# A change to a kernel

A Trainium2 kernel in Tile. Each change is traced through the code before it is run; then its result is given, and at the end why.

## The inputs

From the reference program:

~~~python
D_MODEL = 1024
BATCH = 1
SEQ = 2048
DEPTH = 1
N_META = 16
D_MIX = D_MODEL
GLA_HEADS = 4
GLA_DK = D_MIX // 4 // GLA_HEADS
GLA_DV = D_MIX // 2 // GLA_HEADS
GLA_RANK = 16
GLA_TAU = 16.0
GLA_CHUNK = 64
GLA_PAD = GLA_CHUNK - N_META
SWA_HEADS = 8
SWA_KV_HEADS = 2
SWA_GROUP = SWA_HEADS // SWA_KV_HEADS
SWA_HD = D_MIX // 2 // SWA_HEADS
SWA_WINDOW = 128
SWA_BLOCK = 128
ROPE_DIM = SWA_HD // 4
ROPE_THETA = 500000.0
D_FF = 4 * D_MODEL
EPS = 1e-5
IN_SIZES = (GLA_HEADS * GLA_DK,
            GLA_HEADS * GLA_DK,
            GLA_HEADS * GLA_DV,
            GLA_HEADS * GLA_DV,
            GLA_RANK,
            SWA_HEADS * SWA_HD,
            SWA_KV_HEADS * SWA_HD,
            SWA_KV_HEADS * SWA_HD)
D_IN = sum(IN_SIZES)
kernel_name = "hybrid_gla_swa_sink_meta_layer"
_drawn_inputs = setup_inputs
def setup_inputs(seed: int = 0) -> dict:
    key = jax.random.key(seed)
    ks = jax.random.split(key, 14)
    f32 = jnp.float32
    nrm = lambda k, shape, s: jax.random.normal(k, shape, f32) * s
    return {
        "x": nrm(ks[0], (BATCH, SEQ, D_MODEL), 1.0),
        "meta_tokens": nrm(ks[1], (N_META, D_MODEL), 1.0),
        "norm_mix_w": 1.0 + nrm(ks[2], (DEPTH, D_MODEL), 0.02),
        "w_in": nrm(ks[3], (DEPTH, D_MODEL, D_IN), D_MODEL ** -0.5),
        "w_gate_up": nrm(ks[4], (DEPTH, GLA_RANK, GLA_HEADS * GLA_DK), GLA_RANK ** -0.5),
        "b_gate": nrm(ks[5], (DEPTH, GLA_HEADS * GLA_DK), 0.1),
        "gla_norm_w": 1.0 + nrm(ks[6], (DEPTH, GLA_DV), 0.02),
        "sinks": nrm(ks[7], (DEPTH, SWA_HEADS), 1.0),
        "w_out": nrm(ks[8], (DEPTH, D_MIX, D_MODEL), D_MIX ** -0.5),
        "norm_ff_w": 1.0 + nrm(ks[9], (DEPTH, D_MODEL), 0.02),
        "w_ff1": nrm(ks[10], (DEPTH, D_MODEL, D_FF), D_MODEL ** -0.5),
        "w_ff2": nrm(ks[11], (DEPTH, D_FF, D_MODEL), D_FF ** -0.5),
        "final_norm_w": 1.0 + nrm(ks[12], (D_MODEL,), 0.02),
    }
def setup_inputs(seed=0):
    import zlib
    import numpy as np
    out = dict(_drawn_inputs(seed))
    spreads = {}
    factors = {'norm_mix_w': 3.112,
     'b_gate': 2.82,
     'gla_norm_w': 6.356,
     'sinks': 64.0,
     'norm_ff_w': 10.108,
     'final_norm_w': 8.265}
    for name, (base, spread) in spreads.items():
        noise = np.random.default_rng([zlib.crc32(name.encode()), seed]).standard_normal(out[name].shape)
        drawn = base * np.exp(spread * noise) if base else spread * noise
        out[name] = __import__('jax').numpy.asarray(drawn.astype(out[name].dtype))
    for name, factor in factors.items():
        out[name] = (out[name] * factor).astype(out[name].dtype)
    return out
~~~

## The kernel

This version passes the check below.

~~~python
import math
import numpy as np
import concourse.bass as bass
import concourse.tile as tile
from concourse import mybir
F32 = mybir.dt.float32
F32R = mybir.dt.float32r
U32 = mybir.dt.uint32
AF = mybir.ActivationFunctionType
ALU = mybir.AluOpType
PSUM = bass.MemoryType.PSUM
DRAM = bass.MemoryType.DRAM
P = 128
D = 1024
L = 2048
KT = 8
NM = 16
NB = 512
TB = L // NB
HALF = 1024
FF = 4096
EPS = 1e-5
VC = 656
VH = 328
LEVELS = (64, 32, 16, 8, 4, 2, 1)
F_SK, F_SQ, F_Q, F_K, F_R = 0, 1, 5, 7, 9
NFEAT = 13
class Layer:
    def __init__(self, tc, a, out):
        self.tc, self.nc, self.a, self.out = tc, tc.nc, a, out
    def consts(self, cp):
        nc, a = self.nc, self.a
        t = cp.tile([P, 35], F32, name="vecs", tag="vecs")
        nc.sync.dma_start(out=t, in_=a["vecs"])
        self.nmix, self.nff, self.nfin = t[:, 0:8], t[:, 8:16], t[:, 16:24]
        self.sinks, self.hsel, self.gn = t[:, 24:32], t[:, 32:34], t[:, 34:35]
        self.ones = cp.tile([P, P], F32, name="ones", tag="ones")
        nc.vector.memset(self.ones, 1.0)
        self.eps = cp.tile([P, 1], F32, name="eps", tag="eps")
        nc.vector.memset(self.eps, EPS)
        self.cp = cp
    def more_consts(self):
        nc, a, cp = self.nc, self.a, self.cp
        t = cp.tile([P, 576], F32, name="tabs", tag="tabs")
        nc.sync.dma_start(out=t, in_=a["tabs"])
        self.ident, self.smask = t[:, 0:P], t[:, P:544]
        self.csm = t[:, 544:576].rearrange("p (a n) -> p a n", a=2)
        self.lmask = cp.tile([P, len(LEVELS), 64], U32, name="lmask", tag="lmask")
        nc.sync.dma_start(out=self.lmask, in_=a["lmask"])
        self.wg = cp.tile([17, 256], F32, name="wg", tag="wg")
        nc.sync.dma_start(out=self.wg, in_=a["wg"])
        self.nsink = cp.tile([P, 8], F32, name="nsink", tag="nsink")
        nc.vector.tensor_scalar(self.nsink, self.sinks, -1.0, None, ALU.mult)
    def rsqrt(self, pool, src, n, scale, out, parts=P):
        nc = self.nc
        y = pool.tile([P, NB], F32, name="ny", tag="nt", bufs=2)[:parts, :n]
        t = pool.tile([P, NB], F32, name="nt", tag="nt", bufs=2)[:parts, :n]
        nc.scalar.activation(y, src, AF.Ln, bias=self.eps[:parts], scale=scale)
        nc.scalar.activation(y, y, AF.Exp, scale=-0.5)
        nc.vector.scalar_tensor_tensor(t, src, EPS / scale, y, ALU.add, ALU.mult)
        nc.vector.scalar_tensor_tensor(t, t, -0.5 * scale, y, ALU.mult, ALU.mult)
        nc.vector.scalar_tensor_tensor(out, t, 1.5, y, ALU.add, ALU.mult)
    def sumsq_add(self, src, acc, kt, n=NB, parts=P):
        nc = self.nc
        if kt == 0:
            nc.scalar.activation(acc, src, AF.Square)
        else:
            s = self.np_.tile([P, NB], F32, name="sq", tag="sq", bufs=2)[:parts, :n]
            nc.scalar.activation(s, src, AF.Square)
            nc.gpsimd.tensor_tensor(acc, acc, s, ALU.add)
    def rstd_bc(self, acc, n=NB):
        nc = self.nc
        ps = self.pd.tile([P, NB], F32, name="psn", tag="d")[:, :n]
        nc.tensor.matmul(ps, lhsT=self.ones, rhs=acc, start=True, stop=True)
        rb = self.np_.tile([P, NB], F32, name="rb", tag="rb", bufs=3)[:, :n]
        self.rsqrt(self.np_, ps, n, 1.0 / D, rb)
        return rb
    def rstd_tok(self, accs, n, out):
        nc = self.nc
        m = len(accs)
        ps = self.pd.tile([P, NB], F32, name="psn", tag="d")[:n, :m]
        for j, acc in enumerate(accs):
            nc.tensor.matmul(ps[:, j : j + 1], lhsT=acc, rhs=self.ones[:, :1], start=True, stop=True)
        self.rsqrt(self.np_, ps, m, 1.0 / D, out, parts=n)
    def split_w(self, src, n=1024, eng=None):
        nc, wp = self.nc, self.wp
        raw = wp.tile([P, 1024], F32, name="raw", tag="raw")[:, :n]
        nc.sync.dma_start(out=raw, in_=src)
        wh = wp.tile([P, 1024], F32R, name="wh", tag="wh")[:, :n]
        wl = wp.tile([P, 1024], F32R, name="wl", tag="wl")[:, :n]
        nc.scalar.activation(wh, raw, AF.Copy)
        (eng or nc.gpsimd).tensor_tensor(wl, raw, wh.bitcast(F32), ALU.subtract)
        return wh, wl
    def act(self, name, dt=F32R):
        return self.ap_.tile([P, NB], dt, name=name, tag="act")
    def split_scaled(self, src, w, hl):
        nc = self.nc
        h, l = hl
        nc.scalar.activation(h, src, AF.Copy, scale=w)
        nc.vector.scalar_tensor_tensor(l, src, w, h.bitcast(F32), ALU.mult, ALU.subtract)
    def mm3(self, ps, wh, wl, ah, al, first, last):
        nc = self.nc
        nc.tensor.matmul(ps, lhsT=wh, rhs=ah, start=first, stop=False)
        nc.tensor.matmul(ps, lhsT=wl, rhs=ah, start=False, stop=False)
        nc.tensor.matmul(ps, lhsT=wh, rhs=al, start=False, stop=last)
    def product(self, w, act, nk=KT, k0=0):
        wh, wl = w
        ps = self.pd.tile([P, NB], F32, name="psd", tag="d")
        for k in range(nk):
            c = slice((k0 + k) * P, (k0 + k + 1) * P)
            self.mm3(ps, wh[:, c], wl[:, c], *act(k), k == 0, k == nk - 1)
            if k % 4 == 3 and k != nk - 1:
                yield
        return ps
    def meta_prep(self, cp):
        nc = self.nc
        self.m_sk = cp.tile([P, NM], F32, name="m_sk", tag="m_sk")
        self.m_k = cp.tile([P, 2, NM], F32, name="m_k", tag="m_k")
        self.m_v = cp.tile([NM, VC], F32, name="m_v", tag="m_v")
        xm = cp.tile([P, KT, NM], F32, name="xm", tag="xm")
        nc.sync.dma_start(out=xm, in_=self.a["meta"])
        acc = cp.tile([P, NM], F32, name="macc", tag="macc")
        self.um = []
        for kt in range(KT):
            h = cp.tile([P, NM], F32R, name=f"umh{kt}", tag=f"umh{kt}")
            l = cp.tile([P, NM], F32R, name=f"uml{kt}", tag=f"uml{kt}")
            self.split_scaled(xm[:, kt, :], self.nmix[:, kt : kt + 1], (h, l))
            self.sumsq_add(xm[:, kt, :], acc, kt, NM)
            self.um.append((h, l))
        self.rbm = cp.tile([P, NM], F32, name="rbm", tag="rbm")
        nc.vector.tensor_copy(self.rbm, self.rstd_bc(acc, NM))
        self.rtm = cp.tile([NM, 1], F32, name="rtm", tag="rtm")
        self.rstd_tok([acc], NM, self.rtm)
    def rope(self, sp, raw, cs, n):
        nc = self.nc
        sw = sp.tile([P, NB], F32, name="sw", tag="sw", bufs=1)[:, :n]
        nc.vector.stream_shuffle(sw, raw, [(q + 8) % 16 if q < 16 else q for q in range(32)])
        nc.gpsimd.tensor_tensor(sw, sw, cs[:, 1, :], ALU.mult)
        nc.gpsimd.tensor_tensor(raw, raw, cs[:, 0, :], ALU.mult)
        nc.gpsimd.tensor_tensor(raw, raw, sw, ALU.add)
    def in_prep(self, blk):
        nc, a = self.nc, self.a
        acc = self.np_.tile([P, NB], F32, name="acc", tag="acc", bufs=2)
        row = []
        for kt in range(0, KT, 2):
            x = self.wp.tile([P, 1024], F32, name="x", tag="raw")
            nc.sync.dma_start(out=x, in_=a["x"][blk, :, kt : kt + 2, :].rearrange("p k c -> p (k c)"))
            for k in range(2):
                xk = x[:, k * NB : (k + 1) * NB]
                hl = self.act("uh"), self.act("ul")
                self.split_scaled(xk, self.nmix[:, kt + k : kt + k + 1], hl)
                self.sumsq_add(xk, acc, kt + k)
                row.append(hl)
        return row, acc
    def in_proj(self, hf, sp):
        nc, a = self.nc, self.a
        u, rb, accs, cs = [], [], [], []
        def prep(nb):
            row, acc = self.in_prep(2 * hf + nb)
            u.append(row)
            accs.append(acc)
        def weights(f, eng=None):
            return self.split_w(a["wf"][f].rearrange("p k c -> p (k c)"), eng=eng)
        def evac(f, nb, ps):
            st = sp.tile([P, NB], F32, name="st", tag="st", bufs=3)
            if F_Q <= f < F_K:
                nc.vector.scalar_tensor_tensor(st, ps, 0.125, rb[nb], ALU.mult, ALU.mult)
            else:
                nc.vector.tensor_tensor(st, ps, rb[nb], ALU.mult)
            if f < F_Q:
                self.rope(sp, st, cs[nb], NB)
            nc.sync.dma_start(out=self.feat[2 * hf + nb, :, f, :], in_=st)
        def meta_features(f, w):
            wh, wl = w
            ps = self.pd.tile([P, NB], F32, name="psd", tag="d")[:, :NM]
            for kt in range(KT):
                c = slice(kt * P, (kt + 1) * P)
                self.mm3(ps, wh[:, c], wl[:, c], *self.um[kt], kt == 0, kt == KT - 1)
            dst = self.m_sk if f == F_SK else self.m_k[:, f - F_K, :]
            nc.vector.tensor_tensor(dst, ps, self.rbm, ALU.mult)
            if f == F_SK:
                self.rope(sp, dst, self.csm, NM)
        def features(f):
            w = weights(f)
            for nb in range(2):
                ps = yield from self.product(w, lambda k: u[nb][k])
                evac(f, nb, ps)
                yield
            if hf == 0 and (f == F_SK or F_K <= f < F_R):
                meta_features(f, w)
                yield
        def values(ch):
            ws = []
            for k0, k1 in ((0, 3), (3, 6), (6, 8)):
                ws.append(self.split_w(a["wv"][ch, :, k0:k1, :].rearrange("p k c -> p (k c)"), (k1 - k0) * VH))
            def block(lhs, n):
                ps = self.pd.tile([P, NB], F32, name="psd", tag="d")[:n, :VH]
                for kt in range(KT):
                    ah, al = lhs(kt)
                    wh, wl = (t[:, (kt % 3) * VH : (kt % 3 + 1) * VH] for t in ws[kt // 3])
                    nc.tensor.matmul(ps, lhsT=ah, rhs=wh, start=kt == 0, stop=False)
                    nc.tensor.matmul(ps, lhsT=ah, rhs=wl, start=False, stop=False)
                    nc.tensor.matmul(ps, lhsT=al, rhs=wh, start=False, stop=kt == KT - 1)
                return ps
            if hf == 0:
                ps = block(lambda kt: self.um[kt], NM)
                nc.vector.tensor_scalar(self.m_v[:, ch * VH : (ch + 1) * VH], ps, self.rtm, None, ALU.mult)
            for j in range(8):
                c = slice((j % 4) * P, (j % 4 + 1) * P)
                ps = block(lambda kt: tuple(t[:, c] for t in u[j // 4][kt]), P)
                st = sp.tile([P, NB], F32, name="st", tag="st", bufs=3)[:, :VH]
                nc.scalar.activation(st, ps, AF.Copy, scale=rt[:, j : j + 1])
                nc.sync.dma_start(out=self.vals[8 * hf + j, :, ch * VH : (ch + 1) * VH], in_=st)
                if ch == 1:
                    self.have_v = 8 * hf + j + 1
                yield
        first = range(F_Q, F_Q + 3)
        ws = [weights(first[0], nc.vector)]
        prep(0)
        ws += [weights(f, nc.vector) for f in first[1:]]
        if hf == 0:
            self.more_consts()
        for i, f in enumerate(first):
            ps = yield from self.product(ws[i], lambda k: u[0][k])
            if i == 0:
                rb.append(self.rstd_bc(accs[0]))
            evac(f, 0, ps)
            yield
            if i == 0:
                prep(1)
                rb.append(self.rstd_bc(accs[1]))
                rt = sp.tile([P, 8], F32, name="rt", tag="rt", bufs=2)
                self.rstd_tok([accs[j // 4][:, (j % 4) * P : (j % 4 + 1) * P] for j in range(8)], P, rt)
                if hf == 0:
                    self.meta_prep(sp)
                for nb in range(2):
                    t = sp.tile([P, 2, NB], F32, name="cs", tag="cs", bufs=2)
                    nc.sync.dma_start(out=t, in_=a["cs"][2 * hf + nb])
                    cs.append(t)
        for i, f in enumerate(first):
            ps = yield from self.product(ws[i], lambda k: u[1][k])
            evac(f, 1, ps)
            if hf == 0 and f >= F_K:
                meta_features(f, ws[i])
            yield
        yield from features(F_K + 1)
        yield from values(0)
        yield from values(1)
        for f in range(F_SK, F_Q):
            yield from features(f)
        self.have_s = 8 * hf + 8
        for f in range(F_R, NFEAT):
            yield from features(f)
        self.have_r = 8 * hf + 8
    def swa_setup(self, cp):
        nc = self.nc
        self.kr = cp.tile([P, 4, 272], F32R, name="kr", tag="kr")
        self.vm = cp.tile([64, 2, P], F32R, name="vm", tag="vm")
        self.ptm = cp.tile([64, NB], F32R, name="ptm", tag="ptm")
        for c in range(4):
            nc.vector.tensor_scalar(self.ptm[:, c * P : (c + 1) * P], self.ones[:64], 0.0, None, ALU.mult)
        for c in range(2):
            nc.vector.tensor_scalar(self.vm[:, c, :], self.ones[:64], 0.0, None, ALU.mult)
    def swa_meta(self):
        self.split_keys(self.m_sk, slice(P, P + NM))
        for r in (0, 32):
            self.split_vals(self.m_v[:, 528:656], self.vm[r : r + NM], shift=r)
    def split_keys(self, src, cols):
        nc, kr = self.nc, self.kr
        lo, up = slice(0, 64), slice(64, P)
        a, b = src[lo], src[up]
        nc.scalar.activation(kr[lo, 0, cols], a, AF.Copy)
        nc.scalar.activation(kr[up, 2, cols], b, AF.Copy)
        nc.scalar.activation(kr[up, 1, cols], a, AF.Copy)
        nc.scalar.activation(kr[lo, 3, cols], b, AF.Copy)
        h0 = kr[lo, 0, cols].bitcast(F32)
        h1 = kr[up, 2, cols].bitcast(F32)
        nc.vector.tensor_tensor(kr[lo, 1, cols], a, h0, ALU.subtract)
        nc.vector.tensor_tensor(kr[up, 3, cols], b, h1, ALU.subtract)
        nc.vector.tensor_tensor(kr[up, 0, cols], a, h0, ALU.subtract)
        nc.vector.tensor_tensor(kr[lo, 2, cols], b, h1, ALU.subtract)
    def split_vals(self, src, dst, shift=0):
        nc = self.nc
        s = src.rearrange("p (a b) -> p a b", a=2)
        nc.scalar.activation(dst[:, :, 0:64], s, AF.Copy)
        if shift:
            hi = self.vm[0:NM, :, 0:64].bitcast(F32)
        else:
            hi = dst[:, :, 0:64].bitcast(F32)
        nc.vector.tensor_tensor(dst[:, :, 64:128], s, hi, ALU.subtract)
    def swa_load(self, b, sp):
        nc = self.nc
        blk, j = b // 4, b % 4
        ft = sp.tile([P, 5, P], F32, name="ft", tag="ft")
        nc.sync.dma_start(out=ft, in_=self.feat[blk, :, F_SK:F_Q, j * P : (j + 1) * P])
        vr = sp.tile([P, P], F32, name="vr", tag="vr")
        nc.sync.dma_start(out=vr, in_=self.vals[b, :, 528:656])
        return ft, vr
    def swa(self, sp):
        while not (self.have_s and self.have_v):
            yield
        self.swa_meta()
        ld = self.swa_load(0, sp)
        prev = None
        nblk = L // P
        for b in range(nblk):
            yield
            ft, vr = ld
            nc = self.nc
            cur = 0 if b % 2 else P + NM
            prv = P + NM - cur
            self.split_keys(ft[:, 0, :], slice(cur, cur + P))
            vc = sp.tile([P, 2, P], F32R, name="vc", tag="vc", bufs=2)
            self.split_vals(vr, vc)
            qs = sp.tile([P, 8, P], F32R, name="qs", tag="qs")
            lo, up = slice(0, 64), slice(64, P)
            q = ft[:, 1:5, :]
            nc.scalar.activation(qs[lo, 0:4, :], q[lo], AF.Copy)
            nc.scalar.activation(qs[up, 4:8, :], q[up], AF.Copy)
            nc.vector.tensor_tensor(qs[up, 0:4, :], q[lo], qs[lo, 0:4, :].bitcast(F32), ALU.subtract)
            nc.vector.tensor_tensor(qs[lo, 4:8, :], q[up], qs[up, 4:8, :].bitcast(F32), ALU.subtract)
            yield
            yield
            win = slice(P, 272) if b == 0 else slice(0, 272)
            off = P + NM if b % 2 == 0 else 0
            mask = self.smask[:, off + win.start : off + win.stop]
            oT = sp.tile([P, 4, P], F32, name="oT", tag="oT")
            parts = [(cur, vc)] if b == 0 else [(prv, prev), (cur, vc)]
            pk = []
            for kv in range(2):
                pk.append((yield from self.swa_scores(kv, sp, qs, win, mask)))
            if b + 1 < nblk:
                while self.have_s <= b + 1:
                    yield
                ld = self.swa_load(b + 1, sp)
            for kv in range(2):
                yield from self.swa_values(kv, sp, pk[kv], parts, oT)
            nc.sync.dma_start(out=self.mix[b // 4, :, 4:8, (b % 4) * P : (b % 4 + 1) * P], in_=oT)
            self.done_s = b + 1
            prev = vc
    def swa_scores(self, kv, sp, qs, win, mask):
        nc = self.nc
        w = win.stop - win.start
        p = sp.tile([P, 4, 272], F32, name="p", tag="p", bufs=2)
        st = sp.tile([P, 6, 4], F32, name="sst", tag="sst", bufs=2)
        m, nm, es, sm, rs = (st[:, i, :] for i in range(5))
        for g in range(4):
            ps = self.pm.tile([P, NB], F32, name="sc", tag="sx", bufs=2)[:, :w]
            qh = qs[:, 4 * kv + g, :]
            nc.tensor.matmul(ps, lhsT=qh, rhs=self.kr[:, 2 * kv, win], start=True, stop=False)
            nc.tensor.matmul(ps, lhsT=qh, rhs=self.kr[:, 2 * kv + 1, win], start=False, stop=True)
            nc.vector.tensor_tensor_reduce(p[:, g, win], ps, mask, 0.125, -1e30, ALU.add, ALU.max, m[:, g : g + 1])
            if g % 2:
                yield
        hs = slice(4 * kv, 4 * kv + 4)
        nc.vector.scalar_tensor_tensor(nm, m, -1.0, self.nsink[:, hs], ALU.mult, ALU.min)
        nc.vector.tensor_tensor(es, self.sinks[:, hs], nm, ALU.add)
        nc.scalar.activation(es, es, AF.Exp)
        for g in range(4):
            nc.scalar.activation(
                p[:, g, win], p[:, g, win], AF.Exp, bias=nm[:, g : g + 1], accum_out=sm[:, g : g + 1]
            )
        nc.vector.tensor_tensor(rs, sm, es, ALU.add)
        nc.vector.reciprocal(rs, rs)
        for g in range(4):
            nc.vector.tensor_scalar(p[:, g, win], p[:, g, win], rs[:, g : g + 1], None, ALU.mult)
        return p
    def swa_values(self, kv, sp, p, parts, oT):
        nc = self.nc
        pt = self.pm.tile([P, NB], F32, name="trm", tag="sx", bufs=2)
        for g in range(4):
            nc.tensor.transpose(pt[:NM, g * P : (g + 1) * P], p[:, g, P : P + NM], self.ident)
        nc.scalar.activation(self.ptm[0:NM, :], pt[:NM], AF.Copy)
        nc.vector.tensor_tensor(self.ptm[32 : 32 + NM, :], pt[:NM], self.ptm[0:NM, :].bitcast(F32), ALU.subtract)
        pv = None
        last = 2 * len(parts)
        jobs = [(self.vm[:48, kv, :], [self.ptm[:48, :]])]
        n = 0
        for c0, vv in parts:
            pt = self.pm.tile([P, NB], F32, name="tr", tag="sx", bufs=2)
            for g in range(4):
                nc.tensor.transpose(pt[:, g * P : (g + 1) * P], p[:, g, c0 : c0 + P], self.ident)
            ph = sp.tile([P, NB], F32R, name="ph", tag="ph")
            pl = sp.tile([P, NB], F32R, name="pl", tag="pl")
            nc.scalar.activation(ph, pt, AF.Copy)
            nc.vector.tensor_tensor(pl, pt, ph.bitcast(F32), ALU.subtract)
            jobs.append((vv[:, kv, :], [ph, pl]))
            yield
            if pv is None:
                pv = self.pm.tile([P, NB], F32, name="pv", tag="pv", bufs=1)
            for lhs, rhs in jobs:
                for r in rhs:
                    nc.tensor.matmul(pv, lhsT=lhs, rhs=r, start=n == 0, stop=n == last)
                    n += 1
            jobs = []
        ol = sp.tile([64, NB], F32, name="ol", tag="pl")
        nc.scalar.activation(ol, pv[64:P, :], AF.Copy)
        nc.vector.tensor_tensor(
            oT[64 * kv : 64 * kv + 64].rearrange("p a b -> p (a b)"), pv[0:64, :], ol, ALU.add
        )
        yield
    def log_sigmoid(self, z, out):
        nc = self.nc
        nc.scalar.activation(out, z, AF.Abs)
        nc.scalar.activation(out, out, AF.Exp, scale=-1.0)
        nc.scalar.activation(out, out, AF.Ln, bias=1.0)
        nc.vector.scalar_tensor_tensor(out, z, 0.0, out, ALU.min, ALU.subtract)
    def gla_setup(self, cp):
        nc = self.nc
        self.S = cp.tile([P, 2, 2, P], F32, name="S", tag="S")
        nc.gpsimd.memset(self.S, 0.0)
        self.qpad = cp.tile([P, 2, 2, P], F32, name="qpad", tag="qpad")
        nc.gpsimd.memset(self.qpad, 0.0)
        self.lrT = cp.tile([17, P], F32, name="lrT", tag="lrT")
        nc.vector.memset(self.lrT, 1.0)
    def gpsum(self, name):
        return self.pm.tile([P, NB], F32, name=name, tag="gl", bufs=2)
    def gates(self, gp, lr, n):
        nc = self.nc
        ps = self.gpsum("lr")
        nc.tensor.transpose(ps[:16, :n], lr, self.ident[:n, :n])
        nc.vector.tensor_copy(self.lrT[0:16, :n], ps[:16, :n])
        yield
        ps = self.gpsum("z")
        for hp in range(2):
            nc.tensor.matmul(
                ps[:, hp * n : (hp + 1) * n], lhsT=self.wg[:, hp * P : (hp + 1) * P], rhs=self.lrT[:, :n],
                start=True, stop=True,
            )
        B = gp.tile([P, 2 * P], F32, name="B", tag="B")[:, : 2 * n]
        g = gp.tile([P, 2 * P], F32, name="g", tag="g", bufs=1)[:, : 2 * n]
        self.log_sigmoid(ps[:, : 2 * n], g)
        for c in (slice(0, n), slice(n, 2 * n)):
            nc.vector.tensor_tensor_scan(B[:, c], self.ones[:, :n], g[:, c], 0.0, ALU.mult, ALU.add)
        return B.rearrange("p (a n) -> p a n", a=2)
    def decayed_keys(self, gp, B, k, n):
        nc = self.nc
        kt = gp.tile([P, 2, P], F32, name="kt", tag="kl", bufs=2)[:, :, :n]
        nc.gpsimd.tensor_tensor(kt, B[:, :, n - 1 : n].to_broadcast([P, 2, n]), B, ALU.subtract)
        nc.scalar.activation(kt, kt, AF.Exp, scale=1.0 / 16.0)
        nc.vector.tensor_tensor(kt, kt, k, ALU.mult)
        return kt
    def transpose_keys(self, gp, kt, n):
        nc = self.nc
        ps = self.gpsum("kT")
        for hp in range(2):
            nc.tensor.transpose(ps[:n, hp * P : (hp + 1) * P], kt[:, hp, :], self.ident)
        kT = gp.tile([P, 2 * P], F32, name="kT", tag="kT")[:n]
        nc.scalar.activation(kT, ps[:n, : 2 * P], AF.Copy)
        return kT
    def outer(self, kT, v, n):
        nc = self.nc
        ps = self.gpsum("kv")
        for hp in range(2):
            nc.tensor.matmul(
                ps[:, hp * 256 : (hp + 1) * 256], lhsT=kT[:, hp * P : (hp + 1) * P],
                rhs=v[:n, hp * 256 : (hp + 1) * 256], start=True, stop=True,
            )
        return ps
    def gla_load(self, b, gp):
        nc = self.nc
        qk = gp.tile([P, 4, P], F32, name="qk", tag="qk", bufs=2)
        nc.sync.dma_start(out=qk, in_=self.feat[b // 4, :, F_Q:F_R, (b % 4) * P : (b % 4 + 1) * P])
        v = gp.tile([P, 528], F32, name="v", tag="v", bufs=2)
        nc.sync.dma_start(out=v, in_=self.vals[b, :, 0:528])
        return qk, v
    def gla(self, gp):
        nc = self.nc
        while self.have_v < 1:
            yield
        ld = self.gla_load(0, gp)
        B = yield from self.gates(gp, self.m_v[:, 512:528], NM)
        kt = self.decayed_keys(gp, B, self.m_k, NM)
        yield
        kT = self.transpose_keys(gp, kt, NM)
        yield
        ps = self.outer(kT, self.m_v, NM)
        for hp in range(2):
            for h in range(2):
                r = slice(64 * h, 64 * h + 64)
                c = hp * 256 + h * P
                nc.vector.tensor_copy(self.S[r, hp, h, :], ps[r, c : c + P])
        nblk = L // P
        for b in range(nblk):
            qk, v = ld
            if b + 1 < nblk:
                while self.have_v <= b + 1:
                    yield
                ld = self.gla_load(b + 1, gp)
            yield from self.gla_chunk(b, gp, qk, v)
            self.done_g = b + 1
    def gla_level(self, li, gp, B, k):
        nc = self.nc
        s = LEVELS[li]
        nb = 64 // s
        def view(t):
            return t.rearrange("p a (n two s) -> p (a n) two s", two=2, s=s)
        Bv = view(B)
        c = Bv[:, :, 0, s - 1 : s].to_broadcast([P, 2 * nb, s])
        E = gp.tile([P, 2, P], F32, name="E", tag="E", bufs=2)
        Ev = view(E)
        nc.gpsimd.tensor_tensor(Ev[:, :, 0, :], c, Bv[:, :, 0, :], ALU.subtract)
        nc.gpsimd.tensor_tensor(Ev[:, :, 1, :], Bv[:, :, 1, :], c, ALU.subtract)
        nc.scalar.activation(E, E, AF.Exp, scale=1.0 / 16.0)
        kl = gp.tile([P, 2, P], F32, name="kl", tag="kl", bufs=2)
        nc.gpsimd.tensor_tensor(kl, k, E, ALU.mult)
        ql = gp.tile([P, 2, 2, 64], F32, name="ql", tag="ql", bufs=2)
        qv = self.qpad.rearrange("p h a (n two s) -> p h (a n) two s", two=2, s=s)
        er = Ev[:, :, 1, :].unsqueeze(1).to_broadcast([P, 2, 2 * nb, s])
        nc.vector.tensor_tensor(
            ql.rearrange("p h a (n s) -> p h (a n) s", s=s), qv[:, :, :, 1, :], er, ALU.mult
        )
        return kl, ql
    def gla_level_mm(self, li, AT, kl, ql):
        nc = self.nc
        s = LEVELS[li]
        ps = self.gpsum("lv")
        for hp in range(2):
            nc.tensor.matmul(
                ps[:, hp * P : (hp + 1) * P], lhsT=kl[:, hp, :], rhs=ql[:, :, hp, :], start=True, stop=True
            )
        av = AT.rearrange("p h (n two s) -> p h n two s", two=2, s=s)
        mk = self.lmask[:, li, :].rearrange("p (n s) -> p n s", s=s)
        nc.vector.copy_predicated(
            av[:, :, :, 1, :], mk.unsqueeze(1).to_broadcast([P, 4, 64 // s, s]),
            ps[:, :256].rearrange("p (h n s) -> p h n s", h=4, s=s),
        )
    def gla_chunk(self, b, gp, qk, v):
        nc = self.nc
        cols = slice((b % 4) * P, (b % 4 + 1) * P)
        q, k = qk[:, 0:2, :], qk[:, 2:4, :]
        B = yield from self.gates(gp, v[:, 512:528], P)
        nc.gpsimd.tensor_copy(self.qpad[0:64, 0], q[0:64])
        nc.gpsimd.tensor_copy(self.qpad[64:P, 1], q[64:P])
        qkp = gp.tile([P, 2, P], F32, name="qkp", tag="E", bufs=2)
        nc.gpsimd.tensor_tensor(qkp, q, k, ALU.mult)
        yield
        ps = self.gpsum("dg")
        for hp in range(2):
            nc.tensor.matmul(ps[:, 2 * hp : 2 * hp + 2], lhsT=qkp[:, hp, :], rhs=self.hsel, start=True, stop=True)
        dg = gp.tile([P, 4], F32, name="dg", tag="dg")
        nc.vector.tensor_copy(dg, ps[:, 0:4])
        AT = gp.tile([P, 4, P], F32, name="AT", tag="AT", bufs=1)
        for h in range(4):
            nc.gpsimd.tensor_scalar(AT[:, h, :], self.ident, dg[:, h : h + 1], 1.0, ALU.mult, ALU.mult)
        yield
        lv = [self.gla_level(0, gp, B, k)]
        yield
        for li in range(len(LEVELS)):
            if li + 1 < len(LEVELS):
                lv.append(self.gla_level(li + 1, gp, B, k))
            yield
            self.gla_level_mm(li, AT, *lv[li])
        eB = gp.tile([P, 2, P], F32, name="eB", tag="eB", bufs=1)
        nc.scalar.activation(eB, B, AF.Exp, scale=1.0 / 16.0)
        qB = gp.tile([P, 2, P], F32, name="qB", tag="qB", bufs=1)
        nc.gpsimd.tensor_tensor(qB, q, eB, ALU.mult)
        kt = self.decayed_keys(gp, B, k, P)
        yield
        kT = self.transpose_keys(gp, kt, P)
        yield
        po = self.gpsum("o")
        for h in range(4):
            c = slice(h * P, (h + 1) * P)
            nc.tensor.matmul(po[:, c], lhsT=AT[:, h, :], rhs=v[:, c], start=True, stop=False)
            nc.tensor.matmul(po[:, c], lhsT=qB[:, h // 2, :], rhs=self.S[:, h // 2, h % 2, :], start=False, stop=True)
        o = gp.tile([P, 4, P], F32, name="o", tag="o", bufs=1)
        st = gp.tile([P, 2, 4], F32, name="gst", tag="gst")
        for h in range(4):
            nc.scalar.activation(o[:, h, :], po[:, h * P : (h + 1) * P], AF.Square, accum_out=st[:, 0, h : h + 1])
        t4 = gp.tile([P, 3, 4], F32, name="t4", tag="t4")
        vv, y, t = (t4[:, i, :] for i in range(3))
        nc.vector.tensor_scalar(vv, st[:, 0, :], 1.0 / P, EPS, ALU.mult, ALU.add)
        nc.scalar.activation(y, vv, AF.Ln)
        nc.scalar.activation(y, y, AF.Exp, scale=-0.5)
        nc.vector.tensor_tensor(t, y, y, ALU.mult)
        nc.vector.scalar_tensor_tensor(t, t, -0.5, vv, ALU.mult, ALU.mult)
        nc.vector.scalar_tensor_tensor(st[:, 1, :], t, 1.5, y, ALU.add, ALU.mult)
        nc.vector.tensor_tensor(
            o, po.rearrange("p (h c) -> p h c", h=4), st[:, 1, :].unsqueeze(2).to_broadcast([P, 4, P]), ALU.mult
        )
        yield
        ps = self.outer(kT, v, P)
        for hp in range(2):
            for h in range(2):
                rr = slice(64 * h, 64 * h + 64)
                c = hp * 256 + h * P
                nc.vector.scalar_tensor_tensor(
                    self.S[rr, hp, h, :], self.S[rr, hp, h, :], eB[rr, hp, P - 1 : P], ps[rr, c : c + P],
                    ALU.mult, ALU.add,
                )
        while self.have_r <= b:
            yield
        r = gp.tile([P, 4, P], F32, name="r", tag="r")
        nc.sync.dma_start(out=r, in_=self.feat[b // 4, :, F_R:NFEAT, cols])
        rf = r.rearrange("p a b -> p (a b)")
        sg = gp.tile([P, NB], F32, name="sg", tag="sg", bufs=1)
        self.log_sigmoid(rf, sg)
        nc.scalar.activation(sg, sg, AF.Exp)
        nc.gpsimd.tensor_tensor(sg, sg, rf, ALU.mult)
        yield
        pt = self.gpsum("oT")
        for h in range(4):
            nc.tensor.transpose(pt[:, h * P : (h + 1) * P], o[:, h, :], self.ident)
        mo = gp.tile([P, 4, P], F32, name="mo", tag="o", bufs=1)
        nc.vector.scalar_tensor_tensor(mo.rearrange("p a b -> p (a b)"), pt, self.gn, sg, ALU.mult, ALU.mult)
        nc.sync.dma_start(out=self.mix[b // 4, :, 0:4, cols], in_=mo)
    def trunk(self, blks, halloc, hid_pool):
        nc, a = self.nc, self.a
        nbs = range(len(blks))
        mx = []
        for nb in nbs:
            row = []
            for kt in range(0, KT, 2):
                t = self.wp.tile([P, 1024], F32, name="mx", tag="raw")
                nc.sync.dma_start(out=t, in_=self.mix[blks[nb], :, kt : kt + 2, :].rearrange("p k c -> p (k c)"))
                for k in range(2):
                    h, l = self.act("mh"), self.act("ml")
                    tk = t[:, k * NB : (k + 1) * NB]
                    nc.scalar.activation(h, tk, AF.Copy)
                    nc.vector.tensor_tensor(l, tk, h.bitcast(F32), ALU.subtract)
                    row.append((h, l))
            mx.append(row)
        hs = [[None] * KT for _ in nbs]
        accs = [self.np_.tile([P, NB], F32, name="acc", tag="acc", bufs=2) for _ in nbs]
        for m in range(KT):
            w = self.split_w(a["wo"][m].rearrange("p k c -> p (k c)"))
            for nb in nbs:
                h = halloc()
                nc.sync.dma_start(out=h, in_=a["x"][blks[nb], :, m, :])
                ps = yield from self.product(w, lambda k: mx[nb][k])
                nc.vector.tensor_tensor(h, h, ps, ALU.add)
                self.sumsq_add(h, accs[nb], m)
                hs[nb][m] = h
                yield
        f = [[None] * KT for _ in nbs]
        for nb in nbs:
            for m in range(KT):
                hl = self.act("fh"), self.act("fl")
                self.split_scaled(hs[nb][m], self.nff[:, m : m + 1], hl)
                f[nb][m] = hl
        rb = [self.rstd_bc(accs[nb]) for nb in nbs]
        for g in range(8):
            hid = []
            for t in range(4):
                w = self.split_w(a["w1"][4 * g + t].rearrange("p k c -> p (k c)"))
                row = []
                for nb in nbs:
                    ps = yield from self.product(w, lambda k: f[nb][k])
                    r = self.np_.tile([P, NB], F32, name="fr", tag="sq", bufs=2)
                    nc.vector.scalar_tensor_tensor(r, ps, 0.0, rb[nb], ALU.max, ALU.mult)
                    nc.scalar.activation(r, r, AF.Square)
                    h = hid_pool.tile([P, NB], F32R, name="hh", tag="hid")
                    l = hid_pool.tile([P, NB], F32R, name="hl", tag="hid")
                    nc.scalar.activation(h, r, AF.Copy)
                    nc.vector.tensor_tensor(l, r, h.bitcast(F32), ALU.subtract)
                    row.append((h, l))
                    yield
                hid.append(row)
            if g == 7:
                accs = [self.np_.tile([P, NB], F32, name="acc", tag="acc", bufs=2) for _ in nbs]
            for mp in range(4):
                w = self.split_w(a["w2"][g, mp].rearrange("p m k c -> p (m k c)"))
                for mi in range(2):
                    m = 2 * mp + mi
                    for nb in nbs:
                        ps = yield from self.product(w, lambda k: hid[k][nb], 4, 4 * mi)
                        h = hs[nb][m]
                        nc.vector.tensor_tensor(h, h, ps, ALU.add)
                        if g == 7:
                            self.sumsq_add(h, accs[nb], m)
                        yield
        for nb in nbs:
            rf = self.rstd_bc(accs[nb])
            for m in range(KT):
                h = hs[nb][m]
                nc.vector.scalar_tensor_tensor(h, h, self.nfin[:, m : m + 1], rf, ALU.mult, ALU.mult)
                nc.sync.dma_start(out=self.out[blks[nb], :, m, :], in_=h)
    def drive(self, dense):
        for _ in dense:
            self.mix_stage()
    def mix_stage(self):
        for s in list(self.streams):
            if next(s, self) is self:
                self.streams.remove(s)
    def need_mix(self, n):
        while min(self.done_s, self.done_g) < n:
            self.mix_stage()
    def run(self):
        tc, nc = self.tc, self.nc
        nc.scalar.preload_act_table_set("natural_log_exp_and_others")
        self.have_v = self.have_s = self.have_r = 0
        self.done_s = self.done_g = 0
        with (
            tc.tile_pool(name="scratch", bufs=1, space=DRAM) as dr,
            tc.tile_pool(name="const", bufs=1) as cp,
            tc.tile_pool(name="norm", bufs=1) as self.np_,
            tc.tile_pool(name="wts", bufs=3) as self.wp,
            tc.tile_pool(name="acts", bufs=32) as self.ap_,
            tc.tile_pool(name="pd", bufs=3, space=PSUM) as self.pd,
            tc.tile_pool(name="pm", bufs=1, space=PSUM) as self.pm,
        ):
            self.feat = dr.tile([TB, P, NFEAT, NB], F32, name="feat", tag="feat")
            self.vals = dr.tile([L // P, P, VC], F32, name="vals", tag="vals")
            self.mix = dr.tile([TB, P, KT, NB], F32, name="mix", tag="mix")
            self.consts(cp)
            with (
                tc.tile_pool(name="mixc", bufs=1) as mc,
                tc.tile_pool(name="swa", bufs=1) as sp,
                tc.tile_pool(name="gla", bufs=1) as gp,
            ):
                self.swa_setup(mc)
                self.gla_setup(mc)
                self.streams = [self.gla(gp), self.swa(sp)]
                with tc.tile_pool(name="sa", bufs=1) as sa:
                    self.drive(self.in_proj(0, sa))
                    self.drive(self.in_proj(1, sa))
                with tc.tile_pool(name="hidB", bufs=8) as hb:
                    for blk in range(2):
                        self.need_mix(4 * blk + 4)
                        self.drive(self.trunk([blk], lambda: self.act("h", F32), hb))
                    self.need_mix(16)
            with tc.tile_pool(name="hC", bufs=16) as hc, tc.tile_pool(name="hidC", bufs=16) as hb:
                self.drive(self.trunk([2, 3], lambda: hc.tile([P, NB], F32, name="h", tag="h"), hb))
def rope_tables(pos):
    inv = (1.0 / (np.float32(500000.0) ** (np.arange(0, 16, 2, dtype=np.float32) / np.float32(16)))).astype(np.float32)
    ang = (pos.astype(np.float32)[None, :] * inv[:, None]).astype(np.float32)
    c = np.ones((64, pos.size), np.float32)
    s = np.zeros((64, pos.size), np.float32)
    c[0:8] = c[8:16] = np.cos(ang)
    s[0:8] = -np.sin(ang)
    s[8:16] = np.sin(ang)
    return np.stack([np.tile(c, (2, 1)), np.tile(s, (2, 1))], axis=1)
def layout(inp):
    f = {k: np.asarray(v) for k, v in inp.items()}
    A = {}
    A["x"] = f["x"][0].T.reshape(KT, P, TB, NB).transpose(2, 1, 0, 3)
    A["meta"] = f["meta_tokens"].T.reshape(KT, P, NM).transpose(1, 0, 2)
    vecs = [f[n].reshape(KT, P).T for n in ("norm_mix_w", "norm_ff_w", "final_norm_w")]
    w = f["w_in"][0]
    sq = [np.concatenate([np.arange(64) + 1552 + 64 * t, np.arange(64) + 1552 + 64 * (4 + t)]) for t in range(4)]
    cols = [np.arange(2064, 2192)] + sq + [np.arange(P) + c for c in (0, 128, 256, 384, 1024, 1152, 1280, 1408)]
    A["wf"] = np.stack([w[:, c].reshape(KT, P, P).transpose(1, 0, 2) for c in cols])
    vc = np.concatenate([np.arange(512, 1024), np.arange(1536, 1552), np.arange(2192, 2320)])
    A["wv"] = w[:, vc].reshape(KT, P, 2, VH).transpose(2, 1, 0, 3)
    rows = np.concatenate([np.arange(512)] + [c - 1552 + 512 for c in sq])
    A["wo"] = f["w_out"][0][rows].reshape(KT, P, KT, P).transpose(2, 1, 0, 3)
    A["w1"] = f["w_ff1"][0].reshape(KT, P, 32, P).transpose(2, 1, 0, 3)
    A["w2"] = f["w_ff2"][0].reshape(8, 4, P, 4, 2, P).transpose(0, 3, 2, 4, 1, 5)
    A["wg"] = np.concatenate([f["w_gate_up"][0], f["b_gate"]], axis=0)
    pos = np.arange(L) + NM
    A["cs"] = rope_tables(pos).reshape(P, 2, TB, NB).transpose(2, 0, 1, 3)
    i, j = np.arange(P)[:, None], np.arange(P)[None, :]
    neg = np.float32(-1e30)
    pv = np.where(j > i, np.float32(0), neg)
    cu = np.where(j <= i, np.float32(0), neg)
    mt = np.zeros((P, NM), np.float32)
    tabs = [np.eye(P, dtype=np.float32), cu, mt, pv, mt, cu, rope_tables(np.arange(NM)).reshape(P, 2 * NM)]
    A["tabs"] = np.concatenate(tabs, axis=1)
    lm = np.zeros((P, len(LEVELS), 64), np.uint32)
    jj = np.arange(P)
    for n, s in enumerate(LEVELS):
        for c in range(64):
            blk = c // s
            lm[:, n, c] = (jj // (2 * s) == blk) & (jj % (2 * s) < s)
    A["lmask"] = lm
    hs = np.zeros((P, 2), np.float32)
    hs[:64, 0] = 1
    hs[64:, 1] = 1
    A["vecs"] = np.concatenate(vecs + [np.broadcast_to(f["sinks"][0], (P, 8)), hs, f["gla_norm_w"][0][:, None]], axis=1)
    return {k: np.ascontiguousarray(v) for k, v in A.items()}
def kernel(**inputs):
    import concourse.bacc as bacc
    from concourse.bass_utils import run_bass_kernel_spmd
    A = layout(inputs)
    nc = bacc.Bacc("TRN2", target_bir_lowering=False, num_devices=1)
    aps = {k: nc.dram_tensor(k, v.shape, mybir.dt.from_np(v.dtype), kind="ExternalInput").ap() for k, v in A.items()}
    out = nc.dram_tensor("out", (TB, P, KT, NB), F32, kind="ExternalOutput").ap()
    with tile.TileContext(nc) as tc:
        Layer(tc, aps, out).run()
    res = run_bass_kernel_spmd(nc, [A], core_ids=[0]).results[0]["out"]
    return np.ascontiguousarray(
        np.asarray(res).transpose(0, 3, 2, 1).reshape(1, L, D)
    )
~~~

## The check

Each version is built for the chip and then run in the instruction-level simulator with its race detector on. The run must end, and the outputs must be finite and agree with the reference within bounds. A version can fail by a data race, a semaphore race, a deadlock, NaN or inf, wrong values, a read of memory that it has not written, or a refusal by the build. The simulator fills memory that was never written with NaN and refuses most reads of bytes that still belong to an earlier tile. Tile gives a tile its slot at its first write; tiles of one tag take their slots in the order in which the code first writes them, while other ready work may be reordered; a deadlock over slots is found when the kernel is built. The race detector takes semaphore waits and drains, with what follows from them, as order. Queue order serves between TensorE's matmuls and transposes, except in the row-tile case below; on another engine it does not order a compute instruction's write after an earlier compute instruction's read, whatever the distance. It also counts as data races, when nothing orders them, two engines on one PSUM bank and 32-partition quadrant, reads included; two matmuls from different row tiles of one tiling mode into one bank and quadrant; and two Pool instructions in which different Q7 cores both read or both write the same 16 partitions, the cores being counted from each operand's start partition. A wait on an engine's compute instruction covers its earlier compute instructions. Most reads of SBUF or PSUM bytes last written under another tensor's name are refused, padding included.

## Change 1, to the kernel above

~~~diff
--- before.py
+++ after.py
@@ -70,7 +70,7 @@
             nc.gpsimd.tensor_tensor(acc, acc, s, ALU.add)
     def rstd_bc(self, acc, n=NB):
         nc = self.nc
-        ps = self.pd.tile([P, NB], F32, name="psn", tag="d")[:, :n]
+        ps = self.pm.tile([P, NB], F32, name="psn", tag="sx", bufs=2)[:, :n]
         nc.tensor.matmul(ps, lhsT=self.ones, rhs=acc, start=True, stop=True)
         rb = self.np_.tile([P, NB], F32, name="rb", tag="rb", bufs=3)[:, :n]
         self.rsqrt(self.np_, ps, n, 1.0 / D, rb)
@@ -78,7 +78,7 @@
     def rstd_tok(self, accs, n, out):
         nc = self.nc
         m = len(accs)
-        ps = self.pd.tile([P, NB], F32, name="psn", tag="d")[:n, :m]
+        ps = self.pm.tile([P, NB], F32, name="psn", tag="sx", bufs=2)[:n, :m]
         for j, acc in enumerate(accs):
             nc.tensor.matmul(ps[:, j : j + 1], lhsT=acc, rhs=self.ones[:, :1], start=True, stop=True)
         self.rsqrt(self.np_, ps, m, 1.0 / D, out, parts=n)
@@ -220,23 +220,23 @@
         ws += [weights(f, nc.vector) for f in first[1:]]
         if hf == 0:
             self.more_consts()
+        pss = []
         for i, f in enumerate(first):
-            ps = yield from self.product(ws[i], lambda k: u[0][k])
-            if i == 0:
-                rb.append(self.rstd_bc(accs[0]))
-            evac(f, 0, ps)
-            yield
-            if i == 0:
-                prep(1)
-                rb.append(self.rstd_bc(accs[1]))
-                rt = sp.tile([P, 8], F32, name="rt", tag="rt", bufs=2)
-                self.rstd_tok([accs[j // 4][:, (j % 4) * P : (j % 4 + 1) * P] for j in range(8)], P, rt)
-                if hf == 0:
-                    self.meta_prep(sp)
-                for nb in range(2):
-                    t = sp.tile([P, 2, NB], F32, name="cs", tag="cs", bufs=2)
-                    nc.sync.dma_start(out=t, in_=a["cs"][2 * hf + nb])
-                    cs.append(t)
+            pss.append((yield from self.product(ws[i], lambda k: u[0][k])))
+        rb.append(self.rstd_bc(accs[0]))
+        for i, f in enumerate(first):
+            evac(f, 0, pss[i])
+            yield
+        prep(1)
+        rb.append(self.rstd_bc(accs[1]))
+        rt = sp.tile([P, 8], F32, name="rt", tag="rt", bufs=2)
+        self.rstd_tok([accs[j // 4][:, (j % 4) * P : (j % 4 + 1) * P] for j in range(8)], P, rt)
+        if hf == 0:
+            self.meta_prep(sp)
+        for nb in range(2):
+            t = sp.tile([P, 2, NB], F32, name="cs", tag="cs", bufs=2)
+            nc.sync.dma_start(out=t, in_=a["cs"][2 * hf + nb])
+            cs.append(t)
         for i, f in enumerate(first):
             ps = yield from self.product(ws[i], lambda k: u[1][k])
             evac(f, 1, ps)
~~~

### Trace

1. The hunks in order.
 - `rstd_bc`: `psn` moves from pool `pd`, tag `d` (3 slots), to pool `pm`, tag `sx` (2 slots). Shape [128, 512] F32, sliced `[:, :n]`.
 - `rstd_tok`: the same move, sliced `[:n, :m]`.
 - `in_proj`: the first loop is split. Three `product` results are kept in `pss` (three `d` slots), then comes `rstd_bc(accs[0])`, then three `evac(f, 0, ...)` each with a `yield`, then `prep(1)`, the norms, `meta_prep` and the `cs` loads, which used to sit inside trip `i == 0`.

2. PSUM space. `pd` has 3 slots of tag `d`. `pm` has `sx` 2, `pv` 1 and `gl` 2. Every tile is 512 × 4 = 2048 bytes per partition, one bank, so 3 + 5 = 8 banks, as before. `psn` has the same shape as `sc`, so no slot grows. This closes.

3. Can the three held `d` tiles block? First loop: trip 0 first writes d0 with `mm3(... k == 0 ...)`, trip 1 writes d1, trip 2 writes d2. All three slots are now held. The next request in the code is `rstd_bc(accs[0])`, which under the old tag would have been a fourth `d` tile while three waited on `rb[0]`: a cycle. With hunk 1 it asks for `sx`. Then `evac(5, 0, pss[0])`, `evac(6, ...)` and `evac(7, ...)` read and free d0, d1 and d2.
 Between there and the second loop the code calls `rstd_bc`, `rstd_tok`, and `meta_prep`, which calls both again; all take `sx`. The next `d` tile is the second loop's product for f = 5, written after the evacuations in code order. During the yields only `gla` and `swa` run, and their PSUM comes from `pm`. Three live tiles fit three slots.

4. At the start of hf = 1, are the `d` slots free? The last users are `features(12)` of hf = 0, whose products are each evacuated by `evac(f, nb, ps)` before the next `yield`. Those `st` tiles go through tag `st`, `bufs=3`, and leave by DMA. No later instruction is needed to free them.

5. Does a `psn` in `sx` meet a live `sx` tile of the attention stream across a yield? For hf = 0 the streams stop at `while self.have_v < 1` and at `while not (self.have_s and self.have_v)`, so `sx` is unused until values and shared keys exist. For hf = 1 and for `trunk`, `swa` may be suspended anywhere.
 - `swa_scores`: each `sc` is written by two matmuls and read by `tensor_tensor_reduce(p[:, g, win], ps, ...)` ahead of `if g % 2: yield`.
 - `swa_values`: `trm` is read by the ACT copy and the DVE subtraction before the next yield. Each `tr` is read into `ph` and `pl` before `yield`. What stays live across a yield there is `pv`, tag `pv`.
 So at every yield all readers of every earlier `sx` tile are already in the code.

6. Inside the norm calls: `rstd_bc` writes `ps` by one matmul, and `rsqrt` reads it by `activation(y, src, AF.Ln ...)` and `scalar_tensor_tensor(t, src, ...)`. No yield intervenes. For hf = 0 the slots run rb0 → sx0, rb1 → sx1, `rt` → sx0, `rbm` → sx1, `rtm` → sx0, each freed by reads that precede the next request for that slot. For hf = 1 the tiles of rb0, rb1 and `rt` queue behind finished `sc`/`trm`/`tr` tiles. Every wait points backward in the code, so no slot cycle forms.

7. Could the evacuations wait on something behind them? `evac(5, 0)` needs `rb[0]`, which needs `accs[0]` from `prep(0)`, one `sx` slot, two `nt` slots and one `rb` slot. `rb` has `bufs=3`: hf = 0 uses rb0, rb1 and the meta one. hf = 1's rb0 can take the slot of the meta one, read only by the copy into `rbm`, and hf = 0's rb0 is last read in `features(12)`. `nt` has two slots, both freed within each `rsqrt`. Closed by code order.

8. Stale or unwritten PSUM. A `psn` slot may hold old scores. `rstd_bc` writes and reads the same `[:, :n]`, with n = 512 or 16. `rstd_tok` writes columns 0..m-1 of `[:n]` and reads exactly those: 128 × 8, or 16 × 1. In the other direction, `sc` reads `[:, :w]`, all written; `trm` reads `[:NM]`, all 512 columns written by four transposes; `tr` is wholly written. No stale bytes are read.

9. Accumulation bits. In `rstd_tok` eight matmuls with `start=True` hit one bank. The Trainium skill's PSUM page says the first-matmul flag clears written-bits over the whole bank and quadrants but leaves data. Each column is one complete matmul, so nothing needs a cleared bit later. No other group is open in that bank, since the slot is exclusively held. In the held `d` banks each accumulation group has its own bank, and d0..d2 are closed by `last` before the evacuations.

10. Bank conflicts and row tiles. `sx` now takes K = 128 matmuls of M = 128 or M = 16 beside K = 128 transposes and scores. All span the full 128 rows, so no two row tiles meet in a bank; the K = 48 meta matmul goes to `pv`. Between tiles, the new writer waits on the old tile's ACT and DVE readers through its release. Inside `rsqrt` the DVE read of `src` needs `y`, which follows the ACT read, so the two engines do not share the bank at once.

11. SBUF lifetimes after the reorder. `acts` has 32 slots: `prep(0)` takes 16 and `prep(1)` 16. `prep(1)` now comes after all three `u[0]` products in code, and `u[0]` stays live for later features; 32 fit. `acc` has two slots and both accumulators last until `rstd_tok`: two live. `wh`/`wl` have three slots and three weight sets live until the second loop, unchanged. `raw` tiles, `x` among them, are consumed where they are made. `st`: three evacuations, three slots, each released by its DMA.

12. Names and ordering of values. f is 5, 6, 7 in the first loops, so `if f < F_Q: self.rope(... cs[nb] ...)` is false and `cs` may still be empty. `rb[0]` is appended before `evac(f, 0, ...)`, and `rb[1]` before the second loop. `rt` is assigned before `values`. `self.um` and `rbm` exist before `meta_features(7, ws[2])` in the second loop. The scales are the same: 0.125 for f = 5, 6 and plain for 7, paired by `pss[i]` with `first[i]`.

13. Stream flags. `have_v`, `have_s` and `have_r` are set at the same code places after `in_proj`'s feature writes. Yields in the first loop stay at six: one per product at k = 3, and three after the evacuations. The DMA writes of `feat[.., f, :]` for f = 5..7 still precede any `gla_load` of those blocks, which waits on `have_v`.

14. In `trunk`, `rb = [self.rstd_bc(...)]` and `rf` take `sx` between yields, the case of step 5; for blocks 2 and 3 the streams have ended after `need_mix(16)` and `pm` is still open. `rb` holds at most two live there, plus one `rf`: three slots, and the second `rf` replaces an `rb` tile whose readers are done.

15. Weighing: no fault was found. The riskiest access is the `psn` matmul into `sx` while all three `d` slots are held and the attention stream is suspended. It closes because `swa` leaves no unread `sx` tile at any yield (`tensor_tensor_reduce` before `if g % 2`, `ph`/`pl` before `yield`), and because `evac(f, 0, pss[i])` precedes the next `d` request. The forecast is that the version is built, ends and gives the same values.

Verdict before the run: it passes the check (chance of passing: 94 in 100).

### Result

The version passed the check.

## Why change 1 passed

A near version deadlocked:

~~~text
DeadlockException: Deadlock detected!
Tile cs_2646 (needed by I-2647, InstDMACopy from kernel.py::238) is waiting for a slot of tag 'cs' (without tag= or offset=, a tile's tag is its name) of pool 'sa' (bufs=2); all of that tag's slots are held by cs_467, cs_469.
Tile psn_276 (needed by I-277, InstMatmult from kernel.py::74) is waiting for a slot of tag 'd' of pool 'pd' (bufs=3); all of that tag's slots are held by psd_201, psd_226, psd_251.
Tile wh_583 (needed by I-585, InstActivation from kernel.py::91) is waiting for a slot of tag 'wh' (without tag= or offset=, a tile's tag is its name) of pool 'wts' (bufs=3); all of that tag's slots are held by wh_114, wh_183, wh_189.
[cut]
~~~

From that version to this one:

~~~diff
--- before.py
+++ after.py
@@ -71,5 +71,5 @@
     def rstd_bc(self, acc, n=NB):
         nc = self.nc
-        ps = self.pd.tile([P, NB], F32, name="psn", tag="d")[:, :n]
+        ps = self.pm.tile([P, NB], F32, name="psn", tag="sx", bufs=2)[:, :n]
         nc.tensor.matmul(ps, lhsT=self.ones, rhs=acc, start=True, stop=True)
         rb = self.np_.tile([P, NB], F32, name="rb", tag="rb", bufs=3)[:, :n]
@@ -79,5 +79,5 @@
         nc = self.nc
         m = len(accs)
-        ps = self.pd.tile([P, NB], F32, name="psn", tag="d")[:n, :m]
+        ps = self.pm.tile([P, NB], F32, name="psn", tag="sx", bufs=2)[:n, :m]
         for j, acc in enumerate(accs):
             nc.tensor.matmul(ps[:, j : j + 1], lhsT=acc, rhs=self.ones[:, :1], start=True, stop=True)
~~~

The weak place is the moment after the first loop. `pss.append((yield from self.product(ws[i], lambda k: u[0][k])))` runs three times, so all three slots of tag `d` in pool `pd` hold unread products. Each is freed only by `evac(f, 0, pss[i])`, which multiplies by `rb[0]`, and `rb[0]` comes from `rstd_bc(accs[0])`, written before those evacuations.

In the passing version `rstd_bc` takes its PSUM tile with `self.pm.tile([P, NB], F32, name="psn", tag="sx", bufs=2)`, so it needs no `d` slot. The matmul and `rsqrt` run, `rb[0]` exists, and the three slots come free before the second loop asks for `d` again.

The near version kept `psn` under tag `d`. The message shows exactly that ring: `psn_276` waits for a slot of `d`, held by `psd_201`, `psd_226` and `psd_251`. Those three wait for an `rb[0]` that needs `psn_276`. The waits on `wh_583` and `cs_2646` are likely work queued behind that ring.

The deciding rule, that a slot is freed only after the tile's readers and tiles of a tag are first written in code order, rests on the check's text for the order and fits the message, which names the three holders. Sharing `sx` with the attention stream is safe because its tiles have their readers issued before each `yield`.

On a chip. No chip run of this version is shown, and a pass in the simulator leaves that open.

The trace in hindsight. Step 3 decided it: it counted three held `d` tiles, named the fourth request under the old tag as a cycle, and saw that `sx` breaks it. The near version's message confirms that count tile for tile. Step 5 closed the other real risk, `sx` tiles left unread across a `yield`, and step 2's bank sum, 3 + 5 = 8, holds. The pass settles the doubts on slot order and on stale bytes for this run. No step rested on left-out lines.

To carry over. When a change holds several PSUM results before evacuating them, count the held tiles against the tag's `bufs`, and check that whatever the evacuation needs does not itself request a slot of that tag.
